# Transformer-like trunk: S5 mixer, convolutional feed-forward blocks, attention, final norm

A Trainium2 kernel in Tile, and a series of changes to it. Each change is traced through the code, then its result is given.

The S5 stage computes eight blocks of `w_in` products with the generator `steps`, which `fill` advances between other work; `evac` scales each finished PSUM bank by `rb` and turns it through DRAM into a `u8` tile. A loop of eight trips then builds, per block, the operators `b` and `c`, the local kernel `kx`, the scanned states and the output `y`, which goes through Gelu and a GLU back into `x`. The feed-forward and attention stages follow, with weights split into F32R high and low parts and multiplied by `gemm`. Tile orders reads and writes and hands out slots per tag. Inside `tc.manual_schedule` TensorE, VectorE and ScalarE keep the order of the code, while GpSimd and DMA work may be placed as it becomes ready.

## The inputs

The reference program's inputs, by name, type and shape:

~~~text
x: float32 [1, 512, 1024]
norm_mix: float32 [2, 1024]
norm_ffn: float32 [2, 1024]
norm_kv: float32 [1024]
norm_final: float32 [1024]
ssm_w_in: float32 [1, 1024, 1024]
ssm_a_re: float32 [1, 64, 64]
ssm_a_im: float32 [1, 64, 64]
ssm_log_dt: float32 [1, 64]
ssm_b_re: float32 [1, 64, 64, 16]
ssm_b_im: float32 [1, 64, 64, 16]
ssm_c_re: float32 [1, 64, 16, 64]
ssm_c_im: float32 [1, 64, 16, 64]
ssm_d: float32 [1, 64, 16]
ssm_w_glu: float32 [1, 1024, 2048]
kv_w: float32 [1024, 2048]
attn_w_q: float32 [1, 1024, 1024]
attn_w_o: float32 [1, 1024, 1024]
ffn_w_up: float32 [2, 1024, 5632]
ffn_conv_w: float32 [2, 3, 1, 2816]
ffn_conv_b: float32 [2, 2816]
ffn_w_down: float32 [2, 2816, 1024]
~~~

## The kernel

This version passes the check below. Parts that the changes do not touch are left out, as marked.

~~~python
from contextlib import ExitStack
import concourse.bass as bass
import concourse.tile as tile
from concourse import mybir
from concourse._compat import with_exitstack
F32 = mybir.dt.float32
F32R = mybir.dt.float32r
I32 = mybir.dt.int32
AF = mybir.ActivationFunctionType
ALU = mybir.AluOpType
E = mybir.EngineType
MUL, ADD, SUB, MAX, MIN = ALU.mult, ALU.add, ALU.subtract, ALU.max, ALU.min
PSUM = bass.MemoryType.PSUM
DRAM = bass.MemoryType.DRAM
P = 128
S = 512
KT = 8
NH = 16
FT = 22
FF_CHUNKS = ((0, 8), (8, 15), (15, 22))
EPS = 1e-6
AW = 22
TP = {"ta": 10}
PRE = (11, 12, 10, 5, 3)
F = ((4, 0, 3, 0), (1, 1, 1, 1), (2, 1, 1, 0), (3, 1, 1, 3), (3, 2, 1, 1), (1, 1, 1, 0), (1, 2, 2, 3), (0, 0, 3, 3))
HALVES = 4
X = (2, 1, 0)
TURN, JOIN = 7, 1
SPLIT = 4
STF = 2
XD = ((0, 1), (1, 2), (2, 4), (4, 6), (6, 8))
SQS = (0, 0, 1, 1, 1, 1, 0, 4)
TAB0 = 9
TSUM = 4
SQ = 3
MAGIC = 12582912.0
NMIX0, NFFN0, NKV, NMIX1, NFFN1, NFIN = range(6)
def bc(ap, axis, shape):
    return ap.unsqueeze(axis).to_broadcast(shape)
@with_exitstack
def trunk(ctx: ExitStack, tc: tile.TileContext, A, out):
    nc = tc.nc
    V, SC, PE, GP = nc.vector, nc.scalar, nc.tensor, nc.gpsimd
    const = ctx.enter_context(tc.tile_pool(name="const", bufs=1))
    wp = ctx.enter_context(tc.tile_pool(name="wp", bufs=3))
    tp = ctx.enter_context(tc.tile_pool(name="tp", bufs=1))
    sm = ctx.enter_context(tc.tile_pool(name="sm", bufs=2))
    dr = ctx.enter_context(tc.tile_pool(name="dr", bufs=3, space=DRAM))
    cur = {}
    class Work:
        def __init__(self, name, **bufs):
            self.name, self.bufs = name, bufs
        def __enter__(self):
            self.pool = tc.tile_pool(name=self.name, bufs=1)
            cur["w"] = (self.pool.__enter__(), self.bufs)
        def __exit__(self, *a):
            self.pool.__exit__(*a)
    ps = ctx.enter_context(tc.tile_pool(name="ps", bufs=1, space=PSUM))
    used = []
    def banks_by_tag(**bufs):
        ids = sorted(range(8), key=lambda i: max([n for n, u in enumerate(used) if u == i], default=-1))
        cur["p"] = {}
        for tag, n in bufs.items():
            cur["p"][tag], ids = ids[:n], ids[n:]
    def T(name, dt=F32, tag=None):
        if tag in TP:
            return tp.tile([P, S], dt, tag=tag, name=name, bufs=TP[tag])
        pool, bufs = cur["w"]
        return pool.tile([P, S], dt, tag=tag, name=name, bufs=bufs[tag])
    def TB(name, dt=F32):
        return tp.tile([P, 2 * S], dt, tag="tb", name=name, bufs=3)
    def wide(name, n, tag):
        pool, bufs = cur["w"]
        return pool.tile([P, n * S], F32, tag=tag, name=name, bufs=bufs[tag])
    def N(name, tag, bufs):
        return sm.tile([P, S], F32, tag=tag, name=name, bufs=bufs)
    def B(name, tag="b"):
        ids = cur["p"][tag]
        ids.append(ids.pop(0))
        used.append(ids[-1])
        return ps.tile([P, S], F32, tag=f"b{ids[-1]}", name=name, bufs=1)
    def mm(o, lhsT, rhs, start, stop):
        PE.matmul(o, lhsT=lhsT, rhs=rhs, start=start, stop=stop, skip_group_check=True)
    def stt(o, a, s, b, op0, op1, eng=None):
        (eng or V).scalar_tensor_tensor(out=o, in0=a, scalar=s, in1=b, op0=op0, op1=op1)
    def tt(o, a, b, op, eng=None):
        (eng or V).tensor_tensor(out=o, in0=a, in1=b, op=op)
    def ts(o, a, s1, s2=None, op0=MUL, op1=None):
        if s2 is None:
            V.tensor_scalar(out=o, in0=a, scalar1=s1, scalar2=None, op0=op0)
        else:
            V.tensor_scalar(out=o, in0=a, scalar1=s1, scalar2=s2, op0=op0, op1=op1)
    par = const.tile([P, 168], F32, name="par")
    nc.sync.dma_start(out=par, in_=A["par"])
    cst = par[:, 0:48].rearrange("p (i k) -> p i k", i=6)
    x = const.tile([P, KT, S], F32, name="x")
    for k0, k1 in XD:
        nc.sync.dma_start(out=x[:, k0:k1], in_=A["xT"][:, k0:k1])
    ident = const.tile([P, P], F32, name="ident")
    ones = const.tile([P, P], F32, name="ones")
    GP.memset(ones, 1.0)
    def gcol(i, k):
        return cst[:, i, k:k + 1]
    def load_raw(src, cols, name="w", dma=None):
        raw = wp.tile([P, 8 * P], F32, tag="raw", name=name + "r", bufs=3)[:, :cols * P]
        (dma or nc.sync).dma_start(out=raw, in_=src)
        return raw
    def load_split(src, cols, gain=None, name="w", dma=None):
        raw = load_raw(src, cols, name, dma)
        if gain is not None:
            i, ks = gain if isinstance(gain, tuple) else (gain, slice(0, KT))
            g = cst[:, i, ks]
            n = ks.stop - ks.start
            r3 = raw.rearrange("p (k n) -> p k n", k=n)
            tt(r3, r3, bc(g, 2, [P, n, 8 * P // n]), MUL)
        return split_w(raw, cols, name)
    def split_w(raw, cols, name="w"):
        hi = split_hi(raw, cols, name)
        return hi, split_lo(raw, hi, cols, name)
    def split_hi(raw, cols, name):
        hi = wp.tile([P, 8 * P], F32R, tag="hi", name=name + "h")[:, :cols * P]
        SC.copy(out=hi, in_=raw)
        return hi
    def split_lo(raw, hi, cols, name):
        lo = wp.tile([P, 8 * P], F32R, tag="lo", name=name + "l")[:, :cols * P]
        tt(lo, raw, hi, SUB)
        return lo
    def gemm(bank, w, xs, k0=0, k1=KT, first=None, last=None):
        hi, lo = w
        for k in range(k0, min(k1, len(xs))):
            xh, xl = xs[k]
            c = slice(k * P, (k + 1) * P)
            mm(bank, hi[:, c], xh, k == 0 if first is None else first, False)
            mm(bank, hi[:, c], xl, False, False)
            mm(bank, lo[:, c], xh, False, k == k1 - 1 if last is None else last)
# ... lines 136 to 154 left out
    def rstd(b, stag="st"):
        v = sm.tile([P, 4], F32, name="sv")
        ts(v, b[:, 0:4], 1.0 / 1024.0, EPS, MUL, ADD)
        it = sm.tile([P, 4], I32, name="si")
        ts(it, v.bitcast(I32), 1, op0=ALU.logical_shift_right)
        f = sm.tile([P, 4], F32, name="sf")
        V.tensor_copy(out=f, in_=it)
        yi = sm.tile([P, 4], I32, name="sy")
        ts(yi, f, -1.0, 1597463007.0, MUL, ADD)
        r = sm.tile([P, 4], F32, name="sr0")
        V.tensor_copy(out=r, in_=yi.bitcast(F32))
        for n in range(3):
            q = sm.tile([P, 4], F32, name="sq2")
            tt(q, r, r, MUL)
            stt(q, q, -0.5, v, MUL, MUL)
            r2 = sm.tile([P, 4], F32, name=f"sr{n + 1}")
# ... lines 171 to 180 left out
    class Stat:
        def __init__(self):
            self.acc = None
        def add(self, k):
# ... lines 185 to 188 left out
            else:
                tt(self.acc, self.acc, sq, ADD)
        def finish(self, stag="st"):
            b = B("stat", stag)
            for i in range(4):
                mm(b[:, i:i + 1], self.acc[:, i * P:(i + 1) * P], ones[:, 0:1], True, True)
            return rstd(b, stag)
    def s5(st_next):
        banks_by_tag(st=1, u=2, g=2, kb=1, v=1, y=1)
        with tc.tile_pool(name="s5", bufs=1) as sp, ExitStack() as wctx:
            def L(name, shape, bufs=None, dt=F32):
                return sp.tile([P] + shape, dt, name=name, **({"bufs": bufs} if bufs else {}))
            ldt, are, aim = par[:, 48:80], par[:, 80:112], par[:, 112:144]
            sd, eye16 = par[:, 144:152], par[:, 152:168]
            nid = L("nid", [P], dt=F32R)
            SC.preload_act_table_set("gelu_apprx_tanh_and_others")
            def halves(t):
                return t[:, 0:S], t[:, S:2 * S]
            def T16(name, tag):
                return T(name, tag=tag).rearrange("p (a h) -> p a h", h=16)
            b3, c3 = L("b3", [32, 3, 16]), L("c3", [32, 3, 16])
            def v4(t, a=4):
                return t.rearrange("p (a b) -> p a b", a=a)
            u8s, ys = [], []
            xs, sqs, bus = [], [], []
            def gained():
                k = len(xs)
                xg = T("xg", tag="ys")
                SC.activation(out=xg.rearrange("p (j c) -> p j c", j=8),
                              in_=x[:, k].rearrange("p (c j) -> p j c", j=8)[:, ::-1], func=AF.Copy,
                              scale=gcol(NMIX0, k))
                xs.append(xg)
            def square():
                k = len(sqs)
                t = T("sq", tag="ys")
                SC.activation(out=t, in_=x[:, k], func=AF.Square)
                sqs.append(t)
            for k in range(KT):
                gained()
                for _ in range(SQS[k]):
                    square()
            wis, accs = [], {}
            tags = ("u", "u", "g", "g")
            def w_load(n, q):
                raw = wp.tile([P, 8 * P], F32, tag="raw", name="wi", bufs=3)
                for c in ((slice(0, 256), slice(256, 1024)) if n == 0 else (slice(0, 1024),)):
                    q.dma_start(out=raw[:, c], in_=A["w_in"][n][:, c])
                wis.append(raw)
            w_load(0, GP)
            w_load(1, nc.sync)
            for t, n in ((b3, "b3"), (c3, "c3")):
                nc.sync.dma_start(out=t, in_=A[n])
            w_load(2, nc.sync)
            nc.sync.dma_start(out=ident, in_=A["ident"])
            SC.activation(out=nid, in_=ident, func=AF.Copy, scale=-1.0)
            def steps():
                for n in range(KT):
                    if n > 2:
                        w_load(n, GP)
                    if n == KT - 1:
                        for k in (0, 2, 4):
                            load(k)
                    while len(u8s) < n - 3:
                        yield
                    bu = B("u", tags[n % 4])
                    for k in range(KT):
                        mm(bu, wis[n][:, k * P:k * P + P], xs[k], k == 0, k == KT - 1)
                        if k == KT - 1:
                            bus.append(bu)
                        yield
                for k in range(0, KT - 2, 2):
                    while len(los) <= k // 2 or len(ys) < k + 2:
                        yield
                    for i in range(HALVES):
                        while len(u8s) < (0, 5, 6, 7)[i]:
                            yield
                        if k == 0:
                            accs[i] = B("gl", ("st", "u", "u", "g")[i])
                        for e in range(2):
                            w = [t[:, (2 * i + e) * P:(2 * i + e + 1) * P] for t in (his[k // 2], los[k // 2])]
                            gemm(accs[i], w, ys[k + e:], k1=1, first=k + e == 0, last=False)
                            yield
                while True:
                    yield
            raws, his, los = [], [], []
            def load(k):
                raw = wp.tile([P, 8 * P], F32, tag="raw", name="wvr", bufs=3)
                for i in range(0, HALVES, 2):
                    GP.dma_start(out=raw[:, i * 2 * P:(i + 2) * 2 * P].rearrange("p (h c) -> p h c", h=2),
                                 in_=A["w_glu"][i // 2, :, :, k * P:(k + 2) * P].rearrange("h p c -> p h c"))
                raws.append(raw)
            def prep_hi(n):
                for j in range(len(his), min(len(his) + n, 3)):
                    his.append(split_hi(raws[j], 8, "wv"))
            def prep_lo():
                for j in range(len(los), len(his)):
                    los.append(split_lo(raws[j], his[j], 8, "wv"))
            def fill(n):
                for _ in range(n):
                    next(pe)
            pe = steps()
            def u_out(n):
                u = T("u", tag="ta")
                tt(u.rearrange("p (j c) -> p j c", j=8), bus[n].rearrange("p (j c) -> p j c", j=8),
                   rb.rearrange("p (c j) -> p j c", j=8)[:, ::-1], MUL)
                us = dr.tile([8, 16, 8, 64], F32, tag="us", name="us")
                nc.sync.dma_start(out=us.rearrange("j h g c -> (h g) j c"), in_=u.rearrange("p (j c) -> p j c", j=8))
                u8 = T("u8", tag="ta")
                nc.sync.dma_start(out=u8, in_=us.rearrange("j h g c -> (j h) (g c)"))
                u8s.append(u8)
            def evac(now=True):
                while len(u8s) < (len(bus) if now else evac.ready):
                    u_out(len(u8s))
                evac.ready = len(bus)
            evac.ready = 0
            fill(PRE[0])
# ... lines 305 to 311 left out
            small, blocks = [], []
            def s32(dt=F32):
                i = len(small)
                if i % 16 == 0:
# ... lines 316 to 318 left out
            def op2(a, b, op):
                o = s32()
                tt(o, a, b, op)
                return o
# ... lines 323 to 431 left out
            for i in range(8):
                er, ei = rot[:, i, 0], rot[:, i, 1]
                tt(ra, er, er, MUL)
                tt(rb_, ei, ei, MUL)
                tt(rot[:, i + 1, 0], ra, rb_, SUB)
                stt(rot[:, i + 1, 1], er, 2.0, ei, MUL, MUL)
            tb = L("tb", [2, 32, 64])
            V.memset(tb[:, 0, :, 0:1], 1.0)
            V.memset(tb[:, 1, :, 0:1], 0.0)
            sp2 = wctx.enter_context(tc.tile_pool(name="s5w", bufs=2))
            sh8 = [P, 4, 8, 16]
            def v5(t):
                return t.rearrange("p (a e h) -> p a e h", a=4, e=8)
            def rotations():
                for lv in range(5):
                    n = 1 << lv
                    sh = [P, 2, 32, n]
                    q1, q2 = (wp.tile([P, 8 * P], F32, tag=t, name="tq")[:, :64 * n]
                              .rearrange("p (r q c) -> p r q c", r=2, q=32) for t in ("hi", "lo"))
                    for q_, e_ in ((q1, rot[:, 3 + lv, 0]), (q2, rot[:, 3 + lv, 1])):
                        tt(q_, tb[:, :, :, :n], e_.unsqueeze(1).unsqueeze(3).to_broadcast(sh), MUL)
                    yield
                    tt(tb[:, 0, :, n:2 * n], q1[:, 0], q2[:, 1], SUB)
                    tt(tb[:, 1, :, n:2 * n], q1[:, 1], q2[:, 0], ADD)
                    yield
            turned = {}
            def turn_products(n):
                q = T("tq", tag="tq").rearrange("p (i r q c) -> p i r q c", i=2, r=2, q=4)
                for i in range(2):
                    for j in range(4):
                        SC.activation(out=q[:, i, :, j], in_=tb[:, :, 4 * n + j, :32], func=AF.Copy,
                                      scale=rot[:, 8, i, 4 * n + j:4 * n + j + 1])
                turned[n] = q
            def turn_sums(n):
                pr, q = slice(4 * n, 4 * n + 4), turned.pop(n)
                tt(tb[:, 0, pr, 32:64], q[:, 0, 0], q[:, 1, 1], SUB)
                tt(tb[:, 1, pr, 32:64], q[:, 0, 1], q[:, 1, 0], ADD)
            unit = {}
            def products(m3, pw3, n, e0):
                pr = slice(4 * n, 4 * n + 4)
                k3 = wide("k", 3, "k")
                sh = [P, 12, 8, 16]
                tt(k3.rearrange("p (a e h) -> p a e h", a=12, e=8), bc(m3[:, pr].rearrange("p a t h -> p (a t) h"), 2, sh),
                   bc(pw3[:, pr].rearrange("p a t e -> p (a t) e")[:, :, e0:e0 + 8], 3, sh), MUL)
                return k3.rearrange("p (a t c) -> p a t c", a=4, t=3)
            def sums(o, k3):
                o4 = o.rearrange("p (r a c) -> p r a c", r=2, a=4)
                tt(o4, bc(k3[:, :, 0], 1, [P, 2, 4, P]), k3[:, :, 1:3].rearrange("p a t c -> p t a c"), ADD)
            def op_c(n):
                k3 = products(c3, pwc3, n, 0)
                cm = TB("cm")
                sums(cm, k3)
                unit[n]["c"] = halves(cm)
            def kk(n):
                cmr, cmn = unit[n]["c"]
                bk = B("kk", "kb")
                for q in range(4):
                    o = bk[32 * q:32 * q + 32, 0:128]
                    mm(o, bdr[:, 4 * n + q], v4(cmr)[:, q], True, False)
                    mm(o, bdi[:, 4 * n + q], v4(cmn)[:, q], False, True)
                kx = sp2.tile([P, 240], F32, name="kx", bufs=1)
                GP.memset(kx[:, 0:112], 0.0)
                SC.copy(out=kx[:, 112:240], in_=bk[:, 0:128])
                unit[n]["kx"] = kx
            def kx_(n):
                kx = unit[n].pop("kx")
                stt(kx[:, 112:128], eye16, sd[:, n:n + 1], kx[:, 112:128], MUL, ADD)
                ksc = dr.tile([4, 8, 16, 2, 128], F32, tag="ks", name="ks")
                for q in range(4):
                    k0 = kx[32 * q:32 * q + 32, 0:128]
                    win = bass.AP(k0.tensor, k0.offset, [list(k0.ap[0]), [16, 8], [1, 128]])
                    nc.sync.dma_start(out=ksc[q].rearrange("i h g c -> (h g) i c"), in_=win)
                mt8 = sp2.tile([P, 8, 128], F32, name="m8", bufs=1)
                nc.sync.dma_start(out=mt8.rearrange("p (q g) c -> p q (g c)", q=4),
                                  in_=ksc.rearrange("q i h g c -> (i h) q (g c)"))
                unit[n]["m"] = mt8
            def op_b(n):
                unit[n] = {}
                k3 = products(b3, pw3, n, 1)
                yield
                bn = wide("bn", 2, "bn")
                sums(bn, k3)
                unit[n]["b"] = halves(bn)
            def bt_(n, i):
                pb = B("bt", "kb")
                for q in range(4):
                    PE.transpose(v4(pb)[:, q], v4(unit[n]["b"][i])[:, q], ident)
                bt = T("bts", tag="bt")
                SC.copy(out=bt, in_=pb)
                unit[n].setdefault("bt", []).append(bt)
            def v_(n):
                u83 = v4(u8s[n], 8)
                bts = unit[n].pop("bt")
                vb = B("v", "v")
                vb4 = vb.rearrange("p (r q c) -> p r q c", r=2, q=4)
                for ri in range(2):
                    for q in range(4):
                        for g2 in range(2):
                            mm(vb4[64 * g2:64 * g2 + 64, ri, q],
                               v4(bts[ri])[:, q, 64 * g2:64 * g2 + 64], u83[:, 2 * q + g2], True, True)
                unit[n]["v"] = vb
            decay = {}
            def decays(n):
                decay[n] = sp2.tile([P, 256], F32, name="mt", bufs=1)
                m4 = v4(decay[n])
                SC.copy(out=m4, in_=bc(mg8[:, 4 * n:4 * n + 4], 2, [P, 4, 64]))
                GP.memset(m4[:, :, 0:1].rearrange("p q o -> p (q o)"), 0.0)
            def states(n):
                pr = slice(4 * n, 4 * n + 4)
                vb = unit[n].pop("v")
                turn = tb[:, :, pr].rearrange("p t q c -> p t (q c)")
                sh2 = [P, 2, 2, 256]
                p = wide("p", 2, "p")
                p4 = p.rearrange("p (t r c) -> p t r c", t=2, r=2)
                a1, a2 = p4[:, 0], p4[:, 1]
                tt(p4, bc(v4(vb, 2), 1, sh2), bc(turn, 2, sh2), MUL)
                yield
                wv = T("wv", tag="wv")
                tt(wv[:, 0:256], a1[:, 0], a2[:, 1], ADD)
                tt(wv[:, 256:512], a1[:, 1], a2[:, 0], SUB)
                yield
                rv = T("rv", tag="rv")
                for ri in range(2):
                    c = slice(256 * ri, 256 * ri + 256)
                    V.tensor_tensor_scan(out=rv[:, c], data0=decay[n], data1=wv[:, c], initial=0.0, op0=MUL, op1=ADD)
                if n + 1 < KT:
                    decays(n + 1)
                yield
                p = wide("p", 2, "p")
                p1, p2 = halves(p)
                tt(p.rearrange("p (t r c) -> p t r c", t=2, r=2), bc(v4(rv, 2), 1, sh2), bc(turn, 2, sh2), MUL)
                yield
                xv = T("xv", tag="xv")
                xv4 = xv.rearrange("p (r q c) -> p r q c", r=2, q=4)
                GP.memset(xv4[:, :, :, 0:1].rearrange("p r q o -> p (r q) o"), 0.0)
                r1 = p1.rearrange("p (r q c) -> p r q c", r=2, q=4)
                r2_ = p2.rearrange("p (r q c) -> p r q c", r=2, q=4)
                tt(xv4[:, 0, :, 1:64], r1[:, 0, :, 0:63], r2_[:, 1, :, 0:63], SUB)
                stt(xv4[:, 1, :, 1:64], r1[:, 1, :, 0:63], -1.0, r2_[:, 0, :, 0:63], MUL, SUB)
                unit[n]["x"] = xv4
            def y_in(n):
                u83 = v4(u8s[n], 8)
                mt8 = unit[n].pop("m")
                yb = B("y", "y")
                yb3 = v4(yb)
                for q in range(4):
                    for g2 in range(2):
                        mm(yb3[64 * g2:64 * g2 + 64, q], u83[:, 2 * q + g2], mt8[:, 2 * q + g2], q == 0, False)
                unit[n]["y"] = yb
            def y_state(n):
                t = unit.pop(n)
                yb, xv4 = t["y"], t["x"]
                yb3 = v4(yb)
                for ri, cm in enumerate(t["c"]):
                    for q in range(4):
                        for g2 in range(2):
                            rows = slice(64 * g2, 64 * g2 + 64)
                            mm(yb3[rows, q], xv4[rows, ri, q], v4(cm)[rows, q], False, ri == 1)
                y8 = T("y8", tag="y8")
                SC.activation(out=y8.rearrange("p (j q h) -> p q j h", q=4, j=8),
                              in_=yb.rearrange("p (q j h) -> p q j h", q=4, j=8), func=AF.Gelu_apprx_tanh)
                return y8
            def y_turn(y8):
                yt = B("yt", "y")
                yt3 = v4(yt, 8)
                for j in range(8):
                    for g2 in range(2):
                        rows = slice(64 * g2, 64 * g2 + 64)
                        mm(yt3[rows, j], y8[rows, 64 * j:64 * j + 64], ident[rows, rows], j == 0, False)
                yh, yl = T("yh", F32R, "ys"), T("yl", F32R, "ys")
                SC.copy(out=yh, in_=yt)
                return yt, yh, yl
            def y_low(yt, yh, yl):
                mm(yt, nid, yh, False, False)
                SC.copy(out=yl, in_=yt)
                ys.append((yh, yl))
            def run(gen, n=99):
                for _ in range(n):
                    if next(gen, True) is True:
                        return
            run(op_b(0))
            op_c(0)
            kk(0)
            evac()
            kx_(0)
            fill(PRE[2])
            bt_(0, 0)
            bt_(0, 1)
            table = rotations()
            run(table, TAB0)
            evac()
            v_(0)
            run(op_b(1))
            fill(PRE[3])
            bt_(1, 0)
            bt_(1, 1)
            op_c(1)
            run(table)
            turn_products(0)
            turn_sums(0)
            turn_products(1)
            fill(PRE[4])
            evac()
            decays(0)
            with tc.manual_schedule(engines={E.PE, E.DVE, E.Activation}):
                for n in range(KT):
                    more = n + 2 < KT
                    if n + 1 < KT:
                        kk(n + 1)
                        v_(n + 1)
                    if n and n + 1 < KT:
                        turn_products(n + 1)
                    y_in(n)
                    st, cb = states(n), op_b(n + 2) if more else iter(())
                    for i in range(5):
                        run(st, 1)
                        run(cb, 1)
                        if i == 2:
                            if n + 1 < KT:
                                kx_(n + 1)
                            prep_lo()
                        if i == TSUM and n + 1 < KT:
                            turn_sums(n + 1)
                    fill(F[n][0])
                    y8 = y_state(n)
                    if more:
                        bt_(n + 2, 0)
                    evac(n == 0)
                    if more:
                        op_c(n + 2)
                    fill(F[n][1])
                    yy = y_turn(y8)
                    if more:
                        bt_(n + 2, 1)
                    fill(F[n][2])
                    y_low(*yy)
                    fill(F[n][3])
                    if n:
                        prep_hi(1)
            fill(24)
            cyc = ("g", "kb", "v", "y", "st", "u", "u", "g")
            for n in range(KT):
                for i in (2 * n, 2 * n + 1):
                    src = A["w_glu"][n, i % 2]
                    if i < HALVES:
                        gemm(accs[i], load_split(src[:, 6 * P:], 2, name="wv", dma=GP), ys[6:], k1=2, first=False)
                    else:
                        accs[i] = B("gl", cyc[(i - HALVES) % 8])
                        gemm(accs[i], load_split(src, 8, name="wv", dma=GP), ys)
                bv, bg = accs[2 * n], accs[2 * n + 1]
                sg = T("sg", tag="y8")
                SC.activation(out=sg, in_=bg, func=AF.Sigmoid)
                tt(sg, bv, sg, MUL)
                xn = x[:, n].rearrange("p (c j) -> p j c", j=8)
                tt(xn, xn, sg.rearrange("p (j c) -> p j c", j=8), ADD)
                st_next(n)
    def ffn(layer, prev, st_next):
        with Work(f"ff{layer}", a=24, g=2, acc=2, s=2, u=3, y=8, half=10):
            banks_by_tag(b=7, st=1)
            rb, _ = prev.st.finish()
            ffn_body(layer, prev.xs, rb, st_next)
    def ffn_body(layer, xs, rb, st_next):
        cw = const.tile([P, FT, 4], F32, name="cw")
        nc.scalar.dma_start(out=cw, in_=A["conv"][layer])
        for ci, (f0, f1) in enumerate(FF_CHUNKS):
            acts = []
            for f in range(f0, f1):
                wg = load_split(A["w_up"][layer, f, 0], 8, name="wg")
                bg = B("fg")
                gemm(bg, wg, xs)
                wu = load_split(A["w_up"][layer, f, 1], 8, name="wu")
                bu = B("fu")
                gemm(bu, wu, xs)
                g = T("g", tag="g")
                tt(g, bg, rb, MUL)
                acc = T("acc", tag="acc")
                SC.activation(out=acc, in_=g, func=AF.Identity, scale=cw[:, f, 2:3], bias=cw[:, f, 3:4])
                stt(acc[:, 1:], g[:, :S - 1], cw[:, f, 1:2], acc[:, 1:], MUL, ADD)
                stt(acc[:, 2:], g[:, :S - 2], cw[:, f, 0:1], acc[:, 2:], MUL, ADD)
                s = T("s", tag="s")
                SC.activation(out=s, in_=acc, func=AF.Silu)
                u = T("u", tag="u")
                tt(u, bu, rb, MUL)
                tt(u, u, s, MUL)
                ah, al = T("ah", F32R, "a"), T("al", F32R, "a")
                SC.copy(out=ah, in_=u)
                tt(al, u, ah, SUB)
                acts.append((ah, al))
            for n in range(KT):
                w = load_split(A["w_dn"][layer, n][:, f0 * P:f1 * P], f1 - f0, name="wd")
                if f1 == FT and n == KT - 1 and hasattr(st_next, "last"):
                    st_next.last(w, acts)
                    return
                bd = B("fd")
                gemm(bd, w, acts)
                tt(x[:, n], x[:, n], bd, ADD)
                if ci == len(FF_CHUNKS) - 1:
                    st_next(n)
    def attention(prev, st_next):
        with Work("att", aw=9, tw=4, os=16, o=2, kq=8, kv=2):
            banks_by_tag(z=6, d0=1, d1=1)
            rb, rtok = prev.st.finish("d0")
            with tc.tile_pool(name="at", bufs=1) as ap:
                attention_body(ap, prev.xs, rb, rtok, st_next)
    def attention_body(ap, xs, rb, rtok, st_next):
        consts = {}
        def load_consts():
            for n, wd in (("ntri", P), ("nones", P), ("ident", P), ("mask", P)):
                raw = T("cr", tag="kv")
                nc.scalar.dma_start(out=raw[:, 0:wd], in_=A[n][:, 0:wd])
                consts[n] = t = ap.tile([P, wd], F32R, name="c" + n)
                V.tensor_copy(out=t, in_=raw[:, 0:wd])
        def W2(name, wd, dt=F32R):
            tag = "aw" if dt == F32R else "tw"
            if wd == S:
                return T(name, dt, tag)
            return ap.tile([P, wd], dt, tag=tag + "m", name=name, bufs=5 if dt == F32R else 2)
        class Weight:
            def __init__(self, src, cols, gain=None):
                self.src, self.cols, self.g = src, cols, gain
            def load(self):
                if callable(self.src):
                    self.raw = wp.tile([P, 8 * P], F32, tag="raw", name="awr", bufs=3)
                    self.src(self.raw)
                else:
                    self.raw = load_raw(self.src, self.cols, "aw")
            def gain(self):
                if self.g:
                    g = cst[:, self.g[0], self.g[1]]
                    n = self.g[1].stop - self.g[1].start
                    r3 = self.raw.rearrange("p (k n) -> p k n", k=n)
                    tt(r3, r3, bc(g, 2, [P, n, 8 * P // n]), MUL)
            def hi(self):
                self.h = split_hi(self.raw, self.cols, "aw")
            def lo(self):
                self.w = self.h, split_lo(self.raw, self.h, self.cols, "aw")
        class Proj:
            halves = 2
            def __init__(self, nm, pair, gain, sc):
                self.ws = [Weight(A[nm][pair], 8, (gain, slice(0, KT)))]
                self.pair, self.sc, self.keys = pair, sc, nm == "w_k"
            def step(self, half, tag):
                if half == 0:
                    self.b = B("kqb", tag)
                gemm(self.b, self.ws[0].w, xs, k0=4 * half, k1=4 * half + 4, **edge(half))
            def take(self):
                self.t = T("kq", tag="kv")
                stt(self.t, self.b, self.sc, rb, MUL, MUL)
            def top(self):
                self.a, self.d = T("kqa", F32R, "kq"), T("kqb", F32R, "kq")
                SC.copy(out=self.a[:64], in_=self.t[:64])
                SC.copy(out=self.d[64:], in_=self.t[64:])
# ... lines 784 to 792 left out
            def place(self):
                if self.keys:
                    SC.copy(out=self.a[64:], in_=self.a[:64])
                    SC.copy(out=self.d[:64], in_=self.d[64:])
        class Vals:
            def __init__(self, quad, part):
                self.quad, self.part = quad, part
                self.ws = [Weight(A["w_v"][quad, i], 8, (NKV, slice(4 * i, 4 * i + 4))) for i in range(2)] if part == 0 else []
                if part == 0:
                    vws[quad] = self.ws
            def step(self, half, tag):
                ws = [w.w for w in vws[self.quad]]
                if half == 0:
                    self.b = B("v", tag)
                    if self.part == 0:
                        vvs[self.quad] = ap.tile([P, 4, 4, P], F32R, tag="vv", name="vv", bufs=2)
# ... lines 809 to 825 left out
            def top(self):
                for src, h, _ in self.parts:
                    SC.copy(out=h, in_=src)
            def rest(self):
                for src, h, l in self.parts:
                    tt(l, src, h, SUB)
            def place(self):
                pass
        class Out:
            def __init__(self, n, ends, w=None, at=0):
                self.n, self.ends, self.at = n, ends, at
                self.w = w or Weight(A["w_o"][n][:, ends[0] * P:ends[-1] * P], ends[-1] - ends[0])
                self.ws = [] if w else [self.w]
# ... lines 839 to 844 left out
            def take(self):
                tt(x[:, self.n], x[:, self.n], self.b, ADD)
            def top(self):
                pass
            def rest(self):
                pass
            def place(self):
                pass
        def edge(half):
            return {"first": False} if half else {}
        kq, vvs, vws = {}, {}, {}
        lows = []
        for i in range(2):
            pair = [ap.tile([P, S], F32R, name=f"kl{i}{e}") for e in range(2)]
# ... lines 859 to 864 left out
        class Head:
            def __init__(self, i):
                self.i, self.pair, self.e = i, i // 2, i % 2
                self.rows = slice(64 * self.e, 64 * self.e + 64)
                if self.e == 0:
                    os_.append(T("o", tag="o"))
                self.ot = os_[-1]
            def at(self, kb, skip=0):
                i, c0 = place[kb]
                return self.z[i][:, c0 + skip * P:c0 + width[kb]]
# ... lines 875 to 922 left out
            def weights(self):
                self.w = []
                for z, (wd, _) in zip(self.z, banks):
# ... lines 926 to 929 left out
                    self.w.append((wh, w))
            def low(self, i):
                wh, w = self.w[i]
                wl = W2("wl", banks[i][0])
                tt(wl, w, wh, SUB)
                self.w[i] = wh, wl
            def values(self):
                self.ob = ob = B("ob", f"d{1 - self.e}")
                first = True
                for i, (wd, kbs) in enumerate(banks):
                    for kb in kbs[::-1]:
                        c0 = place[kb][1]
                        for wx in self.w[i]:
                            mm(ob[:, kb * P:S], vvs[self.pair // 2][:, kb, 2 * (self.pair % 2) + self.e],
                               wx[:, c0:c0 + width[kb]], first, kb == 0)
                            first = False
            def turn(self):
                self.tl = T("ol", tag="kv")
                lrows = slice(64 - 64 * self.e, 128 - 64 * self.e)
                SC.copy(out=self.tl[self.rows], in_=self.ob[lrows])
            def join(self):
                tt(self.ot[self.rows], self.ob[self.rows], self.tl[self.rows], ADD)
        os_, osp = [], []
        def split_top():
            if len(osp) < len(os_):
                oh = T("oh", F32R, "os")
                SC.copy(out=oh, in_=os_[len(osp)])
                split_top.h = oh
        def split_rest():
            if len(osp) < len(os_):
                ol = T("ol", F32R, "os")
                tt(ol, os_[len(osp)], split_top.h, SUB)
                osp.append((split_top.h, ol))
# ... lines 963 to 969 left out
        held = Out(0, (0, 3, 6, 8))
        def load_rest(raw):
            nc.sync.dma_start(out=raw.rearrange("p (n c) -> p n c", n=4),
                              in_=A["w_o"][1:5, :, 6 * P:].rearrange("n p c -> p n c"))
# ... lines 974 to 981 left out
        def ahead(done):
            while loaded[0] < min(len(ws), done + 3):
                ws[loaded[0]].load()
                loaded[0] += 1
        side = {(j, h): [] for j in range(-2, len(jobs)) for h in range(2)}
        def split_at(m, js, h):
            p = 2 * js + h
            for q, what in ((p - 1, "gain"), (p, "hi"), (p + 1, "lo")):
                if m < len(ws) and q // 2 < len(jobs) and (what != "gain" or ws[m].g):
                    side[q // 2, q % 2].append((m, what))
# ... lines 992 to 999 left out
        def push(j, h):
            todo.extend(side[j, h])
# ... lines 1002 to 1010 left out
        def beside(j, h):
            push(j, h)
            do("gain", "lo")
            do("hi")
# ... lines 1015 to 1022 left out
        def evac(j):
            for f in (jobs[j].take, jobs[j].top, jobs[j].rest, jobs[j].place):
                f()
        def steps(j, tag):
            for h in range(2):
                beside(j, h)
                jobs[j].step(h, tag)
# ... lines 1030 to 1049 left out
                def fill(c):
                    j, h, tag = slots[c]
                    jobs[j].step(h, "z" if jobs[j] is held else tag)
                    if h and jobs[j] is not held:
                        pend.append(j)
                def take():
                    for j in pend:
                        jobs[j].take()
                def top():
                    for j in pend:
                        jobs[j].top()
# ... lines 1061 to 1065 left out
                def settle():
                    for j in late:
                        jobs[j].place()
                    late.clear()
# ... lines 1070 to 1140 left out
    class Next:
        def __init__(self, gain, split=True):
            self.st, self.gain, self.xs, self.split = Stat(), gain, [], split
        def __call__(self, n):
            self.st.add(n)
            if self.split:
                self.xs.append(split_x(n, self.gain))
    class Final:
        def __init__(self):
            self.st = Stat()
            self.eps = const.tile([P, 1], F32, name="eps")
            GP.memset(self.eps, EPS)
        def __call__(self, n):
            self.st.add(n)
            if n == 0:
                tc.keep_in_program_order(SC.preload_act_table_set("abs_reciprocal_sqrt_and_small"))
        def last(self, w, acts):
# ... lines 1158 to 1161 left out
            total = B("sum", "st")
            def product(i, k0, k1):
                gemm(bs[i], w, [(h[:, halves[i]], l[:, halves[i]]) for h, l in acts], k0, k1, last=k1 == len(acts))
            def out_pair(i, k):
                y = T("yo", tag="y").rearrange("p (k t) -> p k t", k=2)
                for e in range(2):
                    stt(y[:, e], x[:, k + e, halves[i]], gcol(NFIN, k + e), rr[i], MUL, MUL)
                nc.sync.dma_start(out=out[:, k:k + 2, halves[i]], in_=y)
# ... lines 1170 to 1183 left out
            K = len(acts)
# ... lines 1185 to 1198 left out
                    out_pair(i, k)
    stages = A.get("stages", 4)
    nx = Next(NFFN0)
    with Work("s5t", ys=16, k=1, bn=1, bt=2, p=1, wv=1, rv=1, xv=1, y8=1, tq=1):
        s5(nx)
    if stages > 1:
        n2 = Next(None)
# ... lines 1206 to 1214 left out
def _arrays(i):
    import numpy as np
    def units(w):
        k, n = w.shape
        return w.reshape(k // P, P, n // P, P).transpose(2, 1, 0, 3).reshape(n // P, P, k)
    def perm(n):
        return np.arange(n).reshape(8, 4, 2, 16).transpose(0, 2, 1, 3).reshape(-1)
    def states(a):
        return a.reshape(32, 2, 64, -1).transpose(1, 2, 0, 3).reshape(P, 32, -1)
    g = np.stack([i["norm_mix"][0], i["norm_ffn"][0], i["norm_kv"], i["norm_mix"][1], i["norm_ffn"][1], i["norm_final"]])
# ... lines 1225 to 1235 left out
    eye16 = np.tile(np.repeat(np.eye(16, dtype=np.float32), 2, axis=0), (4, 1))
# ... lines 1237 to 1241 left out
    a["mask"] = np.tile(np.tril(np.ones((P, P), np.float32)) * np.float32(-1e30), (1, 2))
# ... lines 1243 to 1252 left out
def kernel(**inputs):
# ... lines 1254 to 1258 left out
    for name, a in _arrays({k: _np.asarray(v) for k, v in inputs.items()}).items():
        arrays[f"in_{name}"] = a
        aps[name] = nc.dram_tensor(f"in_{name}", a.shape, mybir.dt.from_np(a.dtype), kind="ExternalInput").ap()
    out = nc.dram_tensor("out_y", (P, KT, S), F32, kind="ExternalOutput").ap()
# ... lines 1263 to 1268 left out
~~~

## The check

Each version is built for the chip and then run in the instruction-level simulator with its race detector on. The run must end, and the outputs must be finite and agree with the reference within bounds. A version can fail by a data race (a PSUM bank conflict among them), a semaphore race, a deadlock, NaN or inf, wrong values, a read of memory that it has not written, or a refusal by the build. The simulator fills memory that was never written with NaN and refuses most reads of bytes that still belong to an earlier tile. Tile gives a tile its slot at its first write; tiles of one tag take their slots in the order in which the code first writes them, while other ready work may be reordered; a deadlock over slots is found when the kernel is built.

## Change 1, to the kernel above

~~~diff
--- before.py
+++ after.py
@@ -439,6 +439,9 @@
             V.memset(tb[:, 0, :, 0:1], 1.0)
             V.memset(tb[:, 1, :, 0:1], 0.0)
             sp2 = wctx.enter_context(tc.tile_pool(name="s5w", bufs=2))
+            zeroed = {"kx": sp2.tile([P, 240], F32, name="kx", bufs=1), "mt": sp2.tile([P, 256], F32, name="mt", bufs=1)}
+            GP.memset(zeroed["kx"][:, 0:112], 0.0)
+            GP.memset(v4(zeroed["mt"])[:, :, 0:1].rearrange("p q o -> p (q o)"), 0.0)
             sh8 = [P, 4, 8, 16]
             def v5(t):
                 return t.rearrange("p (a e h) -> p a e h", a=4, e=8)
@@ -489,8 +492,7 @@
                     o = bk[32 * q:32 * q + 32, 0:128]
                     mm(o, bdr[:, 4 * n + q], v4(cmr)[:, q], True, False)
                     mm(o, bdi[:, 4 * n + q], v4(cmn)[:, q], False, True)
-                kx = sp2.tile([P, 240], F32, name="kx", bufs=1)
-                GP.memset(kx[:, 0:112], 0.0)
+                kx = zeroed["kx"]
                 SC.copy(out=kx[:, 112:240], in_=bk[:, 0:128])
                 unit[n]["kx"] = kx
             def kx_(n):
@@ -507,11 +509,20 @@
                 unit[n]["m"] = mt8
             def op_b(n):
                 unit[n] = {}
-                k3 = products(b3, pw3, n, 1)
-                yield
                 bn = wide("bn", 2, "bn")
-                sums(bn, k3)
                 unit[n]["b"] = halves(bn)
+                if n < 2:
+                    sums(bn, products(b3, pw3, n, 1))
+                    return
+                for i in range(2):
+                    pr = slice(4 * n + 2 * i, 4 * n + 2 * i + 2)
+                    kp = sp2.tile([P, 768], F32, name="kp", bufs=1)
+                    tt(kp.rearrange("p (a e h) -> p a e h", a=6, e=8),
+                       bc(b3[:, pr].rearrange("p a t h -> p (a t) h"), 2, [P, 6, 8, 16]),
+                       bc(pw3[:, pr].rearrange("p a t e -> p (a t) e")[:, :, 1:9], 3, [P, 6, 8, 16]), MUL, GP)
+                    k3 = kp.rearrange("p (a t c) -> p a t c", a=2, t=3)
+                    o4 = bn.rearrange("p (r a c) -> p r a c", r=2, a=4)[:, :, 2 * i:2 * i + 2]
+                    tt(o4, bc(k3[:, :, 0], 1, [P, 2, 2, P]), k3[:, :, 1:3].rearrange("p a t c -> p t a c"), ADD, GP)
             def bt_(n, i):
                 pb = B("bt", "kb")
                 for q in range(4):
@@ -530,12 +541,9 @@
                             mm(vb4[64 * g2:64 * g2 + 64, ri, q],
                                v4(bts[ri])[:, q, 64 * g2:64 * g2 + 64], u83[:, 2 * q + g2], True, True)
                 unit[n]["v"] = vb
-            decay = {}
             def decays(n):
-                decay[n] = sp2.tile([P, 256], F32, name="mt", bufs=1)
-                m4 = v4(decay[n])
-                SC.copy(out=m4, in_=bc(mg8[:, 4 * n:4 * n + 4], 2, [P, 4, 64]))
-                GP.memset(m4[:, :, 0:1].rearrange("p q o -> p (q o)"), 0.0)
+                m4 = v4(zeroed["mt"])
+                SC.copy(out=m4[:, :, 1:64], in_=bc(mg8[:, 4 * n:4 * n + 4], 2, [P, 4, 63]))
             def states(n):
                 pr = slice(4 * n, 4 * n + 4)
                 vb = unit[n].pop("v")
@@ -553,7 +561,7 @@
                 rv = T("rv", tag="rv")
                 for ri in range(2):
                     c = slice(256 * ri, 256 * ri + 256)
-                    V.tensor_tensor_scan(out=rv[:, c], data0=decay[n], data1=wv[:, c], initial=0.0, op0=MUL, op1=ADD)
+                    V.tensor_tensor_scan(out=rv[:, c], data0=zeroed["mt"], data1=wv[:, c], initial=0.0, op0=MUL, op1=ADD)
                 if n + 1 < KT:
                     decays(n + 1)
                 yield
@@ -561,9 +569,7 @@
                 p1, p2 = halves(p)
                 tt(p.rearrange("p (t r c) -> p t r c", t=2, r=2), bc(v4(rv, 2), 1, sh2), bc(turn, 2, sh2), MUL)
                 yield
-                xv = T("xv", tag="xv")
-                xv4 = xv.rearrange("p (r q c) -> p r q c", r=2, q=4)
-                GP.memset(xv4[:, :, :, 0:1].rearrange("p r q o -> p (r q) o"), 0.0)
+                xv4 = zeroed["xv"].rearrange("p (r q c) -> p r q c", r=2, q=4)
                 r1 = p1.rearrange("p (r q c) -> p r q c", r=2, q=4)
                 r2_ = p2.rearrange("p (r q c) -> p r q c", r=2, q=4)
                 tt(xv4[:, 0, :, 1:64], r1[:, 0, :, 0:63], r2_[:, 1, :, 0:63], SUB)
@@ -609,7 +615,7 @@
                 for _ in range(n):
                     if next(gen, True) is True:
                         return
-            run(op_b(0))
+            op_b(0)
             op_c(0)
             kk(0)
             evac()
@@ -621,7 +627,7 @@
             run(table, TAB0)
             evac()
             v_(0)
-            run(op_b(1))
+            op_b(1)
             fill(PRE[3])
             bt_(1, 0)
             bt_(1, 1)
@@ -633,6 +639,8 @@
             fill(PRE[4])
             evac()
             decays(0)
+            zeroed["xv"] = T("xv", tag="xv")
+            GP.memset(zeroed["xv"].rearrange("p (r q c) -> p r q c", r=2, q=4)[:, :, :, 0:1].rearrange("p r q o -> p (r q) o"), 0.0)
             with tc.manual_schedule(engines={E.PE, E.DVE, E.Activation}):
                 for n in range(KT):
                     more = n + 2 < KT
@@ -642,10 +650,11 @@
                     if n and n + 1 < KT:
                         turn_products(n + 1)
                     y_in(n)
-                    st, cb = states(n), op_b(n + 2) if more else iter(())
+                    if more:
+                        op_b(n + 2)
+                    st = states(n)
                     for i in range(5):
                         run(st, 1)
-                        run(cb, 1)
                         if i == 2:
                             if n + 1 < KT:
                                 kx_(n + 1)
~~~

The change keeps `kx`, `mt` and `xv` as tiles zeroed once, and moves `op_b` for `n >= 2` to GpSimd in two halves through `kp`. Two things are to be checked: whether each rewrite of a `zeroed` tile follows the last read of its previous contents and spares its zero columns, and whether `op_b(n + 2)` writes `bn` only after `bt_(n + 1, 1)` has read it.

`kk(n)` copies into `kx[:, 112:240]` and `kx_(n)` updates 112:128, so the zeros in 0:112 stay. The DMAs through `win` read columns 16·i + c, which are 0 to 239. `kk(n + 1)` stands in trip n, while `kx_(n)` stands in trip n − 1 or ahead of the loop, so Tile orders the new copy behind those reads. `decays(n + 1)` follows both scans of trip n and writes `m4[:, :, 1:64]`. The two writes of `xv4` cover 1:64, and `y_state(n)` reads the tile before `states(n + 1)` is issued. Every zero column survives, and every rewrite follows its readers.

`bn` has one slot. `bt_(n + 1, 1)` stands in trip n − 1, or ahead of the loop for n = 0, and `op_b(n + 2)` stands in trip n, so the transposes that free the slot come first. Each half fills 6·8·16 = 768 columns of `kp` and adds into `[:, :, 2 * i:2 * i + 2]`, so the two cover all four groups. `bt_(n + 2, 0)` and `op_c(n + 2)` come later in that trip, after `unit[n + 2]` is made.

Verdict: it passes the check.

Result: the version passed the check.

## Change 2, to the kernel above

~~~diff
--- before.py
+++ after.py
@@ -439,6 +439,9 @@
             V.memset(tb[:, 0, :, 0:1], 1.0)
             V.memset(tb[:, 1, :, 0:1], 0.0)
             sp2 = wctx.enter_context(tc.tile_pool(name="s5w", bufs=2))
+            zeroed = {"kx": sp2.tile([P, 240], F32, name="kx", bufs=1), "mt": sp2.tile([P, 256], F32, name="mt", bufs=1)}
+            GP.memset(zeroed["kx"][:, 0:112], 0.0)
+            GP.memset(v4(zeroed["mt"])[:, :, 0:1].rearrange("p q o -> p (q o)"), 0.0)
             sh8 = [P, 4, 8, 16]
             def v5(t):
                 return t.rearrange("p (a e h) -> p a e h", a=4, e=8)
@@ -446,8 +449,8 @@
                 for lv in range(5):
                     n = 1 << lv
                     sh = [P, 2, 32, n]
-                    q1, q2 = (wp.tile([P, 8 * P], F32, tag=t, name="tq")[:, :64 * n]
-                              .rearrange("p (r q c) -> p r q c", r=2, q=32) for t in ("hi", "lo"))
+                    q1, q2 = (t[:, :64 * n].rearrange("p (r q c) -> p r q c", r=2, q=32)
+                              for t in (wide("tp", 2, "p"), TB("tp")))
                     for q_, e_ in ((q1, rot[:, 3 + lv, 0]), (q2, rot[:, 3 + lv, 1])):
                         tt(q_, tb[:, :, :, :n], e_.unsqueeze(1).unsqueeze(3).to_broadcast(sh), MUL)
                     yield
~~~

The change adds zeroed `kx` and `mt` tiles that nothing reads, and takes the scratch tiles of `rotations` from tags `p` and `tb` rather than `hi` and `lo`. Two things are to be checked: whether the added tiles free the single `kx` and `mt` slots for `kk` and `decays`, and whether the `p` and `tb` slots suffice while `rotations` is suspended across `op_c(1)`.

`zeroed` asks `sp2` for `kx` and `mt`, the names that `kk` and `decays` also use, each with `bufs=1`. Each added tile has one access, its `GP.memset`. `kk(0)` and `decays(0)` make fresh tiles, whose slots wait only for those memsets. `kx_` and its DMAs use `unit[n]`, and the scan reads `decay[n]`, so no later reader holds either added tile. Both slots come free.

`rotations` has five levels with two yields each. `run(table, TAB0)` takes nine, which stops it after the products of level 4, with one `p` tile and one `tb` tile live. Levels 0 to 3 have already issued the sums that free theirs.

Until `run(table)` resumes, `op_b(1)` asks for `k` and `bn`, and `op_c(1)` asks for `k` and a `cm`. The three `tb` slots hold `cm` 0, the level 4 scratch and `cm` 1. `p` is next asked for in `states(0)`, after the last sums. `op_c(2)` follows `y_state(0)`, which ends `cm` 0. The widest scratch is 64·16 = 1024 columns, exactly `2 * S`.

Verdict: it passes the check.

Result: the version passed the check.

## Change 3, on top of change 1

~~~diff
--- before.py
+++ after.py
@@ -21,8 +21,8 @@
 EPS = 1e-6
 AW = 22
 TP = {"ta": 10}
-PRE = (11, 12, 10, 5, 3)
-F = ((4, 0, 3, 0), (1, 1, 1, 1), (2, 1, 1, 0), (3, 1, 1, 3), (3, 2, 1, 1), (1, 1, 1, 0), (1, 2, 2, 3), (0, 0, 3, 3))
+PRE = (11, 14, 14, 9, 10)
+F = ((0, 0, 0, 0),) * 2 + ((1, 1, 1, 1),) * 6
 HALVES = 4
 X = (2, 1, 0)
 TURN, JOIN = 7, 1
@@ -213,28 +213,38 @@
             xs, sqs, bus = [], [], []
             def gained():
                 k = len(xs)
-                xg = T("xg", tag="ys")
-                SC.activation(out=xg.rearrange("p (j c) -> p j c", j=8),
-                              in_=x[:, k].rearrange("p (c j) -> p j c", j=8)[:, ::-1], func=AF.Copy,
-                              scale=gcol(NMIX0, k))
-                xs.append(xg)
+                xg, h, l = T("xg", tag="ta"), T("xgh", F32R, "ys"), T("xgl", F32R, "ys")
+                SC.activation(out=xg, in_=x[:, k], func=AF.Copy, scale=gcol(NMIX0, k))
+                SC.copy(out=h, in_=xg)
+                tt(l, xg, h, SUB, GP)
+                xs.append((h, l))
+            sq_tiles = [T("sqb", tag="bt") for _ in range(2)] + [T("sqw", tag=t) for t in ("wv", "tq")]
+            for t in ("p", "bn"):
+                sq_tiles += halves(wide("sq2", 2, t))
             def square():
                 k = len(sqs)
-                t = T("sq", tag="ys")
+                t = sq_tiles[k]
                 SC.activation(out=t, in_=x[:, k], func=AF.Square)
                 sqs.append(t)
+            wis, accs = [], {}
+            tags = ("u", "u", "g", "g")
+            def w_load(n, q):
+                raw = wp.tile([P, 8 * P], F32, tag="raw", name="wi", bufs=3)
+                hi = wp.tile([P, 8 * P], F32R, tag="hi", name="wih")
+                lo = wp.tile([P, 8 * P], F32R, tag="lo", name="wil")
+                for c in ((slice(0, 256), slice(256, 1024)) if n == 0 else (slice(0, 1024),)):
+                    q.dma_start(out=raw[:, c], in_=A["w_in"][n][:, c])
+                    if n == 0:
+                        SC.copy(out=hi[:, c], in_=raw[:, c])
+                    else:
+                        GP.tensor_copy(out=hi[:, c], in_=raw[:, c])
+                    tt(lo[:, c], raw[:, c], hi[:, c], SUB, GP)
+                wis.append((hi, lo))
+            w_load(0, GP)
             for k in range(KT):
                 gained()
                 for _ in range(SQS[k]):
                     square()
-            wis, accs = [], {}
-            tags = ("u", "u", "g", "g")
-            def w_load(n, q):
-                raw = wp.tile([P, 8 * P], F32, tag="raw", name="wi", bufs=3)
-                for c in ((slice(0, 256), slice(256, 1024)) if n == 0 else (slice(0, 1024),)):
-                    q.dma_start(out=raw[:, c], in_=A["w_in"][n][:, c])
-                wis.append(raw)
-            w_load(0, GP)
             w_load(1, nc.sync)
             for t, n in ((b3, "b3"), (c3, "c3")):
                 nc.sync.dma_start(out=t, in_=A[n])
@@ -252,7 +262,7 @@
                         yield
                     bu = B("u", tags[n % 4])
                     for k in range(KT):
-                        mm(bu, wis[n][:, k * P:k * P + P], xs[k], k == 0, k == KT - 1)
+                        gemm(bu, [t[:, k * P:] for t in wis[n]], xs[k:], k1=1, first=k == 0, last=k == KT - 1)
                         if k == KT - 1:
                             bus.append(bu)
                         yield
@@ -289,7 +299,7 @@
             pe = steps()
             def u_out(n):
                 u = T("u", tag="ta")
-                tt(u.rearrange("p (j c) -> p j c", j=8), bus[n].rearrange("p (j c) -> p j c", j=8),
+                tt(u.rearrange("p (j c) -> p j c", j=8), bus[n].rearrange("p (c j) -> p j c", j=8)[:, ::-1],
                    rb.rearrange("p (c j) -> p j c", j=8)[:, ::-1], MUL)
                 us = dr.tile([8, 16, 8, 64], F32, tag="us", name="us")
                 nc.sync.dma_start(out=us.rearrange("j h g c -> (h g) j c"), in_=u.rearrange("p (j c) -> p j c", j=8))
@@ -449,8 +459,8 @@
                 for lv in range(5):
                     n = 1 << lv
                     sh = [P, 2, 32, n]
-                    q1, q2 = (wp.tile([P, 8 * P], F32, tag=t, name="tq")[:, :64 * n]
-                              .rearrange("p (r q c) -> p r q c", r=2, q=32) for t in ("hi", "lo"))
+                    q1, q2 = (t[:, :64 * n].rearrange("p (r q c) -> p r q c", r=2, q=32)
+                              for t in (wide("tp", 2, "p"), TB("tp")))
                     for q_, e_ in ((q1, rot[:, 3 + lv, 0]), (q2, rot[:, 3 + lv, 1])):
                         tt(q_, tb[:, :, :, :n], e_.unsqueeze(1).unsqueeze(3).to_broadcast(sh), MUL)
                     yield
@@ -631,6 +641,7 @@
             fill(PRE[3])
             bt_(1, 0)
             bt_(1, 1)
+            op_b(2)
             op_c(1)
             run(table)
             turn_products(0)
@@ -650,8 +661,6 @@
                     if n and n + 1 < KT:
                         turn_products(n + 1)
                     y_in(n)
-                    if more:
-                        op_b(n + 2)
                     st = states(n)
                     for i in range(5):
                         run(st, 1)
@@ -663,17 +672,19 @@
                             turn_sums(n + 1)
                     fill(F[n][0])
                     y8 = y_state(n)
-                    if more:
-                        bt_(n + 2, 0)
                     evac(n == 0)
                     if more:
                         op_c(n + 2)
                     fill(F[n][1])
                     yy = y_turn(y8)
                     if more:
-                        bt_(n + 2, 1)
+                        bt_(n + 2, 0)
                     fill(F[n][2])
                     y_low(*yy)
+                    if more:
+                        bt_(n + 2, 1)
+                    if n + 3 < KT:
+                        op_b(n + 3)
                     fill(F[n][3])
                     if n:
                         prep_hi(1)
~~~

The change splits `w_in` and the gained `x` into F32R high and low parts, rehouses the squares and rotation scratch, and reschedules `fill` and `op_b`. Two things are to be checked: whether the `xgh` and `xgl` readers that free `ys` slots are issued before `y_turn` needs them, and whether the new views in `gained` and `u_out` give `u` the same element order.

Eight `xgh` and eight `xgl` tiles fill the 16 `ys` slots, and the last reader of pair k is product k of block 7, step 57 + k. `PRE` adds up to 11 + 14 + 14 + 9 + 10 = 58 steps. With the 3·2 = 6 steps of `fill(STF)`, the `evac()` calls after 31 and 45 steps leave three and five `u8s`, so `len(u8s) < n - 3` costs no step even for block 7. Steps 57 to 64 therefore free all 16 slots before the loop, which serve `y_turn(0)` and `y_turn(1)`, although `F` is zero in those trips. Block 7 has thus also ended before `y_turn(2)` and `y_turn(3)`.

`xg` now keeps token order, so bank column 8c + j is that token. The view `"p (c j) -> p j c"` with `[:, ::-1]` puts token 8c + 7 − j at `u` position (j, c). The old `gained` stored that same order, and the view of `rb` selects the same token, so the element order of `u` is unchanged.

`op_b(2)` follows `bt_(1, 1)`, and `op_b(n + 3)` follows `bt_(n + 2, 1)`, so each of these rewrites of `bn` comes after the transposes that read it. `w_load(n)` for n > 2 takes the `hi` and `lo` slots of block n − 3, whose products all come earlier.

Verdict: it passes the check.

Result: the version passed the check.
